# A change to a kernel

A Trainium2 kernel in raw Bass. Each change is traced through the code before it is run; then its result is given, and at the end why.

## The inputs

From the reference program:

~~~python
D_MODEL = 1024
BATCH = 1
SEQ = 512
DEPTH = 1
HEAD_DIM = 64
N_BRANCHES = 4
BRANCH_WIDTH = D_MODEL // 4
A_HEADS = BRANCH_WIDTH // HEAD_DIM
A_PATTERNS = ((128, 1), (512, 4), (2048, 16))
A_BLOCK = 128
B_HEADS = BRANCH_WIDTH // HEAD_DIM
B_LATENT = D_MODEL // 16
IDX_HEADS = 8
IDX_DIM = 32
TOPK_MAX = 256
TOPK_DIV = 4
Q_BLOCK = 128
C_HEADS = 4
C_KEY_DIM = 32
C_VAL_DIM = BRANCH_WIDTH // C_HEADS
C_GATE_RANK = 16
C_GATE_TAU = 16.0
C_CHUNK = 64
D_HEADS = 4
D_HEAD_SIZE = BRANCH_WIDTH // D_HEADS
D_DECAY_RANK = 16
D_ICLR_RANK = 16
D_GATE_RANK = 32
D_GN_EPS = 64e-5
D_IN_WIDTH = 3 * BRANCH_WIDTH + D_DECAY_RANK + D_ICLR_RANK + D_GATE_RANK
RPB_BUCKETS = 32
RPB_MAX_DIST = 2048
RPB_HEADS = A_HEADS + B_HEADS
MOE_GROUPS = 4
MOE_PER_GROUP = 8
MOE_EXPERTS = MOE_GROUPS * MOE_PER_GROUP
MOE_TOPK = 2
MOE_HIDDEN = 256
DN_ALPHA = (2 * DEPTH) ** 0.25
DN_BETA = (8 * DEPTH) ** -0.25
LN_EPS = 1e-5
IN_WIDTH = sum(w for _, w in IN_SPLITS)
DEPTH_2 = 2
GRID_W = 64
def setup_inputs(seed=0):
    out = dict(first_inputs(seed))
    for name, value in second_inputs(seed + 1).items():
        if name != "x":
            out[name + "_2"] = value
    return out
def setup_inputs(seed=0):
    import zlib
    import numpy as np
    out = dict(_drawn_inputs(seed))
    spreads = {}
    factors = {'b_kv_gain': 3.473,
     'c_norm_gain': 3.212,
     'd_w2': 3.517,
     'd_a0': 3.596,
     'd_k_k': 8.0,
     'd_k_a': 3.297,
     'd_gn_w': 4.162,
     'd_gn_b': 8.0,
     'router_g_bias': 6.278,
     'router_e_bias': 6.493,
     'norm_mem_g_2': 8.0,
     'ret_norm_g_2': 6.73,
     'pool_scale_2': 4.256,
     'na_q_norm_g_2': 8.0,
     'na_k_norm_g_2': 8.0,
     'na_rpb_2': 56.615,
     'mem_q_norm_g_2': 8.0,
     'mem_k_norm_g_2': 8.0,
     'norm_ffn_g_2': 2.965}
    for name, (base, spread) in spreads.items():
        noise = np.random.default_rng([zlib.crc32(name.encode()), seed]).standard_normal(out[name].shape)
        drawn = base * np.exp(spread * noise) if base else spread * noise
        out[name] = __import__('jax').numpy.asarray(drawn.astype(out[name].dtype))
    for name, factor in factors.items():
        out[name] = (out[name] * factor).astype(out[name].dtype)
    return out
~~~

## The kernel

This version passes the check below. Parts that the changes do not touch are left out, as marked.

~~~python
import math
from contextlib import ExitStack, contextmanager
import numpy as np
import concourse.bass as bass
from concourse import mybir
F32 = mybir.dt.float32
F32R = mybir.dt.float32r
ALU = mybir.AluOpType
ACT = mybir.ActivationFunctionType
AX = mybir.AxisListType
SEQ, D, FF, LAYERS, EXPERTS = 512, 1024, 2816, 2, 32
KT = D // 128
# ... lines 13 to 21 left out
FIRST_CHUNKS = 37
MOE_CHUNKS = 3
LAYER_CHUNKS = 66
# ... lines 25 to 28 left out
OVERFLOW = 2 * (-(-(2 * SEQ // (ROWS + 1)) // 2))
# ... lines 30 to 34 left out
RING = 17
# ... lines 36 to 40 left out
EARLY_CHUNKS = len(EARLY) // 2
# ... lines 42 to 48 left out
KEPT = CONST["up_same"]
# ... lines 50 to 59 left out
NA_TABLE = 60
class Kernel:
    def __init__(self, nc, dram):
        self.nc, self.dram, self.tensors = nc, dram, 0
        self.cleared_before, self.stages, self.together = ExitStack(), 0, None
class Order:
    def __init__(self, engine, sem):
        self.engine, self.sem, self.n = engine, sem, 0
# ... lines 68 to 71 left out
class Stream:
    def __init__(self, nc, ctx, dram):
        self.dram = dram
# ... lines 75 to 78 left out
        self.rounded = ctx.enter_context(nc.semaphore("w_rounded"))
        self.split = ctx.enter_context(nc.semaphore("w_split"))
        self.used = ctx.enter_context(nc.semaphore("w_used"))
        self.blocks = 0
# ... lines 83 to 97 left out
    def load(self, sp, upto=None):
# ... lines 99 to 123 left out
    def subtract(self, engine, upto=None):
# ... lines 125 to 146 left out
    def product(self, pe, out, moving, start, stop):
        hi, lo = self.take(pe)
        self.released(pe.matmul(out, hi, moving[0], start=start, stop=False))
        pe.matmul(out, hi, moving[1], start=False, stop=False)
        return pe.matmul(out, lo, moving[0], start=False, stop=stop)
# ... lines 152 to 160 left out
    with memory(k, w_hi=("r", SLOTS, CHUNK), w_lo=("r", SLOTS, CHUNK)) as (k.ws.hi, k.ws.lo):
        yield
@contextmanager
def halves_of_activations(k):
    with memory(k, xh=("r", KT, SEQ), xl=("r", KT, SEQ)) as (k.xh, k.xl):
        yield
class EarlyGates:
    def __init__(self, k, nc, ctx, first_chunk, tiles, banks, out):
# ... lines 169 to 173 left out
        self.rounded = ctx.enter_context(nc.semaphore("gate_rounded"))
        self.split = ctx.enter_context(nc.semaphore("gate_split"))
        self.blocks = self.n_copied = self.n_stored = self.n_rounded = self.n_split = 0
# ... lines 177 to 185 left out
    def prepare(self, act):
        for j in range(self.n_rounded, min(self.tiles, self.n_copied + 2)):
            act.wait_ge(self.loaded[j // 2 % 2], 16 * (j // 4 + 1))
            if j >= 2:
                act.wait_ge(self.made, j - 1)
            act.activation(self.hi[:, j % 2, :], self.part(j), ACT.Copy).then_inc(self.rounded, 1)
            self.n_rounded = j + 1
# ... lines 193 to 215 left out
        end = self.n_copied + n
# ... lines 217 to 232 left out
    def end(self, sp):
        assert self.n_stored == self.tiles
        for s in self.stored:
            sp.wait_ge(s, 8 * self.tiles)
# ... lines 237 to 244 left out
        with together(k, drained=drained), stage(k, *names) as out:
# ... lines 246 to 253 left out
def together(k, drained=False):
    nc = k.nc
    held, sems = ExitStack(), []
    with nc.Block(no_gpsimd_drain=not drained) as block:
        k.together = (block, held, sems)
        yield
        k.together = None
    k.cleared_before.close()
    k.cleared_before = held
    engines = (nc.sync, nc.scalar, nc.vector, nc.tensor, nc.gpsimd)
    for n, s in enumerate(sems):
        engines[n % len(engines)].sem_clear(s)
@contextmanager
def memory(k, **shapes):
    with ExitStack() as ctx:
        out = []
        for name, shape in shapes.items():
            dt = F32
            if shape[0] in ("r", "i"):
                dt, shape = (F32R if shape[0] == "r" else mybir.dt.int32), shape[1:]
            k.tensors += 1
            out.append(ctx.enter_context(k.nc.sbuf_tensor(f"{name}_{k.tensors}", [128, *shape], dt)))
        yield out[0] if len(out) == 1 else out
# ... lines 277 to 284 left out
        k.ws.load(sp, upto=1)
        k.ws.n_loaded = 1
# ... lines 287 to 329 left out
        k.ws.n_split = 1
    return names, dict(sync=sync, scalar=scalar, gpsimd=gpsimd, tensor=tensor, vector=vector)
def project(k, tiles, out, token_major, moving=None, n_moving=SEQ, first=None, aside=None, memory_aside=None,
            order=None, selection=None):
    ws = k.ws
# ... lines 335 to 435 left out
    with memory(k, nrm=((13 if mean else 4), n)) as b:
        yield b[:, 0:2, :], b[:, 0:3, :], b[:, 3, :], b[:, 4, :] if mean else None, b[:, 5:13, :] if mean else None
def norm_programs(k, src, gain, bias, eps, mean, buffers, hi=None, lo=None, out=None, n=SEQ, loads=()):
    ones = const(k, "ones")
    sq, y, rstd, mu, cent = buffers
# ... lines 441 to 471 left out
        act.activation(rstd, rstd, ACT.Exp, scale=-0.5).then_inc(rstd_ready, 1)
# ... lines 473 to 511 left out
    return names, dict(sync=sync, tensor_start=tensor_start, tensor=tensor, scalar=scalar, vector=vector)
def halve_programs(k, gain, wait_tile):
    names = ("tile_rounded", "tile_done")
    def scalar(act, t, tile_rounded, tile_done):
        wait_tile(act, t)
        act.activation(k.xh[:, t, :], k.res[:, t, :], ACT.Identity, scale=gain(t)).then_inc(tile_rounded, 1)
    def vector(dve, t, tile_rounded, tile_done):
        dve.wait_ge(tile_rounded, t + 1)
        dve.scalar_tensor_tensor(k.xl[:, t, :], k.res[:, t, :], gain(t), k.xh[:, t, :].bitcast(F32), ALU.mult,
                                 ALU.subtract).then_inc(tile_done, 1)
    return names, dict(scalar=scalar, vector=vector)
# ... lines 523 to 532 left out
    ws = k.ws
    late = [u for u in range(4 * KT) if u not in early]
    with memory(k, yh=("r", KT, SEQ), yl=("r", KT, SEQ), mh=("r", KT, SEQ), ml=("r", KT, SEQ), sig=(2, SEQ),
                part=(2, SEQ), ahead=(4, SEQ)) as (yh, yl, mh, ml, sig, part, ahead):
# ... lines 537 to 540 left out
        product_names, product = product_programs(k, KT, mh, ml, scale_residual,
                                                  [(len(late) + i) % 4 for i in range(2)])
# ... lines 543 to 680 left out
    ws = k.ws
    bank = [k.bank[b] for b in banks]
# ... lines 683 to 704 left out
    return names, dict(tensor=tensor, vector=vector)
# ... lines 706 to 720 left out
        act.activation(k.rstd, k.rstd, ACT.Exp, scale=-0.5).then_inc(rstd_ready, 1)
# ... lines 722 to 728 left out
    return names, dict(tensor=tensor, scalar=scalar, scalar_end=scalar_end, vector=vector)
# ... lines 730 to 741 left out
    with memory(k, att_p=(6, SEQ), att_s=(6, 4)) as (prob, small), \
# ... lines 743 to 892 left out
                    step(dve.tensor_tensor(y, y, kept["work"][:, p, :], ALU.mult))
# ... lines 894 to 911 left out
                            step(dve.tensor_tensor(p, b, u["bias"], ALU.add))
                            terms = p, u["select"]
                        dve.tensor_tensor_reduce(p, *terms, -u["scale"], LARGEST, ALU.add, ALU.min,
                                                 small[:, i % 6, 0:1]).then_inc(biased, 1)
# ... lines 916 to 946 left out
    return names, dict(loads=loads, loads_end=loads_end, scalar=scalar, tensor=tensor, vector=vector)
# ... lines 948 to 968 left out
        act.activation(total, total, ACT.Exp, scale=-0.5).then_inc(mem_rstd_ready, 1)
# ... lines 970 to 990 left out
    return names, dict(loads=loads, loads_end=loads_end, scalar=scalar, tensor=tensor, tensor_end=tensor_end,
                       vector=vector, vector_end=vector_end)
# ... lines 993 to 995 left out
    with memory(k, hn_sq=(2, SEQ), hn_r=(len(jobs), SEQ)) as (sq, r), \
# ... lines 997 to 1056 left out
    squares, rstd = ckv_work[:, 0, :], ckv_work[:, 1, :]
# ... lines 1058 to 1165 left out
    return names, dict(loads=loads, scalar=scalar, tensor=tensor, vector=vector)
# ... lines 1167 to 1178 left out
        return act.activation(tmp, tmp, ACT.Exp, scale=-1.0)
    def log(act):
        return act.activation(tmp, tmp, ACT.Ln, bias=k.eps[:, 3:4])
# ... lines 1182 to 1185 left out
        last = chunked(cum)[:, :, 63:64].to_broadcast([128, 8, 64])
# ... lines 1187 to 1189 left out
        act.activation(ki, cum, ACT.Exp, scale=-1.0)
# ... lines 1191 to 1197 left out
    return dict(tensor=tensor, absolute=absolute, least=least, exponent=exponent, log=log, sum=total, left=left,
                up_to=up_to, rest=rest, scale=scale)
def mixers_ab(k, pj, av, bias_dram, select, kvt, decays):
    yb = k.yb
    kvt = kvt.rearrange("p (t n) -> p t n", n=128)
    with memory(k, strips=(4, STRIP), moved=(SEQ,)) as (strips, moved):
# ... lines 1204 to 1219 left out
        for i, head in [(i, 2 * pair + half) for pair in range(4) for i in range(4) for half in range(2)]:
# ... lines 1221 to 1230 left out
            units.append(dict(q=q, keys=keys, n=n, scale=0.125, strip=head, values=values, pair=2 * b + h // 2,
                              bias=strips[:, head % 4, 384 - 128 * i:384 - 128 * i + n],
# ... lines 1233 to 1257 left out
    with memory(k, e_tmp=(SEQ,), kut=(4, 128), att=(4, 4, 128), st=(8, 256)) as (tmp, kut, att, st):
# ... lines 1259 to 1329 left out
def mixer_d(k, pj, av, cv, scratch):
# ... lines 1331 to 1345 left out
    with memory(k, tl=(SEQ,), zs=(2, 4)) as (tl, zs):
# ... lines 1347 to 1479 left out
    return dict(y=[k.yb[:, 6, :], k.yb[:, 7, :]], bonus=bonus, gate=ga, weight=lambda p: p1("gn_w", p),
                bias=lambda p: p1("gn_b", p), eps=k.eps[:, 2:3])
def delta_chunks(k, at, bt, kt, rt, vt, btt, ktt, zs, free):
    SETS, LAG = 15, 3
# ... lines 1484 to 1495 left out
    before = lambda c, n: SETS * (c // 2) + n
    taken_before = lambda c, n: len(on_vector) * (c // 2) + sum(m < n for m in on_vector)
    copied_before = lambda c, n: len(on_scalar) * (c // 2) + sum(m < n for m in on_scalar)
    with memory(k, d_own=(9, SEQ), d_r=(2, 256), d_u=(2, 256), d_z=(2, 64)) as (own, rr_all, uu_all, z), \
# ... lines 1500 to 1704 left out
def moe(k, gain1, bias1, gain2, bias2):
    ws = k.ws
    c0 = FIRST_CHUNKS - EARLY_CHUNKS
    expert0 = FIRST_CHUNKS
    assert ws.n_loaded == c0 and ws.n_split == c0 and ws.blocks == 16 * c0
    ws.skipped, ws.limit = EARLY_CHUNKS + EXPERTS * MOE_CHUNKS + LAYERS * MEM_CHUNKS, None
    ws.plan(0)
    ws.to_load = c0 + SLOTS
    ident, ones, up, numbers = const(k, "ident"), const(k, "ones"), const(k, "up"), const(k, "count")
# ... lines 1714 to 1716 left out
    with memory(k, ring=(RING - RELOADED - 4, CHUNK), work=(13 * SEQ,), xt=(3, KT * 128), xtm=(4, D),
# ... lines 1718 to 1763 left out
        squares = [work[:, D * n:D * n + D].rearrange("p (t n) -> p t n", n=128) for n in (2, 3)]
# ... lines 1765 to 1774 left out
        mem_out = [slots[n[1] % RING][:, 0:2 * SEQ] for n in mem_numbers]
        keys_bank, values_bank = (k.bank[6], k.bank[7]), (k.bank[3], k.bank[1])
        logit_rows = nrm[0:36, 6, :]
        halves = [slice(0, SEQ), slice(SEQ, 2 * SEQ)]
        tile = lambda t: slice(128 * t, 128 * t + 128)
# ... lines 1780 to 1785 stand in the diff
                engine.wait_ge(over_in[PASS_CHUNKS * (n % 2) + 2 * part + side], 16 * (n // 2 + 1))
            else:
                own = number(b, part, side)
                loads = sum(PASS_ORDER[c // PASS_CHUNKS][0] == "base" for c in range(own % RING, own + 1, RING))
                engine.wait_ge(chunk_in[own % RING], 16 * loads)
        def wait_used(engine, c):
            b, part = c // PASS_CHUNKS, c % PASS_CHUNKS // 2
            if part < 2:
                engine.wait_ge(g_used, 2 * b + part + 1)
            else:
                engine.wait_ge(y_ready, 2 * b + 2)
        def wait_released(engine, b, part, side):
            if number(b, part, side) >= RING:
                wait_used(engine, number(b, part, side) - RING)
        @block.sync
        def _(sp):
# ... lines 1802 to 1836 left out
            ws.to_load = c0 + SLOTS + 1
            ws.load(sp)
            sp.dma_start(k.par2[:, :], k.dram["params2"][0, :, :]).then_inc(params_in, 16)
# ... lines 1840 to 1846 stand in the diff
            weight_rows = ws.dram.rearrange("c p n -> (c p) n")
# ... lines 1848 to 1892 left out
        def _(pe):
# ... lines 1894 to 1980 left out
            def memory_keys(i, p):
# ... lines 1982 to 1985 left out
                if p:
                    last.then_inc(mem_ready, 1)
            def memory_values(i, q):
# ... lines 1989 to 1992 left out
                if q:
                    last.then_inc(mem_ready, 1)
# ... lines 1995 to 1999 left out
                memory_values(0, q)
# ... lines 2001 to 2013 stand in the diff
                    pe.wait_ge(y_low, PASSES)
                    pe.wait_ge(y_high, PASSES)
                if q == 1:
                    pe.wait_ge(mem_copied, 2)
                if q == 3:
                    pe.wait_ge(mem_copied, 3)
                for t in range(KT):
                    last = pe.transpose(k.bank[2 * q + t // 4][:, tile(t % 4)], xtm[:, q, tile(t)], ident)
# ... lines 2022 to 2033 stand in the diff
                act.wait_ge(rows_turned, n + 1)
                act.activation(xtm[:, n // 2, halves[n % 2]], k.bank[2 + n % 2][:, :], ACT.Copy).then_inc(rows_out, 1)
            def rows_low(b):
# ... lines 2037 to 2039 left out
                act.activation(xt[:, b % 3, halves[0]], k.bank[2][:, :], ACT.Copy).then_inc(x_low, 1)
            def y_out_low(b):
# ... lines 2042 to 2044 left out
                act.activation(y_rows[b % 2][:, 0:SEQ], k.bank[4][:, :], ACT.Copy).then_inc(y_low, 1)
# ... lines 2046 to 2048 left out
            act.activation(logit_rows, k.bank[4][0:36, :], ACT.Identity, bias=route_bias).then_inc(logits_copied, 1)
# ... lines 2050 to 2057 left out
            for u, c in enumerate(grid_order):
# ... lines 2059 to 2061 left out
                act.dma_start(k.grid_dram[:, SEQ * c:SEQ * c + SEQ], grid_rows[u][0:n_grid, :]).then_inc(grid_stored, 16)
# ... lines 2063 to 2073 left out
            def rows_to_features(q):
                act.wait_ge(back_turned, 2 * q + 1)
                for t in range(4):
# ... lines 2077 to 2098 stand in the diff
                act.wait_ge(rstd_done, 4 * q + 1)
                act.activation(rstd, rstd, ACT.Exp, scale=-0.5).then_inc(rstd_done, 1)
                act.wait_ge(rstd_done, 4 * q + 2)
                act.activation(shift, mean, ACT.Copy, scale=rstd).then_inc(rstd_done, 1)
                act.wait_ge(rstd_done, 4 * q + 3)
                act.activation(shift, shift, ACT.Copy, scale=-1.0).then_inc(rstd_done, 1)
                act.wait_ge(rstd_done, 4 * q + 4)
# ... lines 2106 to 2117 stand in the diff
            step = Order(dve, order)
# ... lines 2119 to 2213 left out
            blocks = numbers[:, 0:OVERFLOW].rearrange("p (b e) -> p b e", e=1).to_broadcast([128, OVERFLOW, 32])
# ... lines 2215 to 2245 left out
            def rows_to_features(q):
# ... lines 2247 to 2250 left out
                last.then_inc(res_ready2, 1)
            for q in range(4):
# ... lines 2253 to 2256 left out
                for half in range(2):
                    step(dve.bn_stats(stats[:, q, 6 * half:6 * half + 6], xtm[:, q, halves[half]]))
                dve.bn_aggr(moments[:, q, 0:2], stats[:, q, :]).then_inc(summed_y, 1)
# ... lines 2260 to 2266 stand in the diff
    assert ws.blocks == 16 * chunk0 and ws.to_split == chunk0 + 10
    heads = [(pj[:, T2[n] + p, :], par(g)) for n, g in (("nq", "naq"), ("nk", "nak"), ("mq", "memq")) for p in range(2)]
    heads.append((mk[:, :, :].rearrange("p a n -> p (a n)"), par("memk")))
    eighth = (0, 1, 4, 5)
    first_turn, last_turn = T2["rq"], T2["rq"] + 3
    tables = k.dram["tables"]
    at = 2 * SEQ + 2 * STRIP
    sq, r = k.yb[:, 0:2, :], k.yb[:, 2:4, :]
    cos, sin, turned = (k.yb[:, j, :] for j in (4, 5, 6))
    rotate, blk = const(k, "rotate"), const(k, "blk64")
# ... lines 2277 to 2286 stand in the diff
                   "pool_ready", "pool_product", "pool_scaled", "rows_ready", "rows_copied", "factors_turned",
                   "grid_in", "vector_order", *half_names) as (
                block, mats_in, mem_in, tables_in, strips_in, share_in,
                product_ready, product_copied, head_squared, head_summed, head_log, head_rstd, head_done,
                rotated, rotated_read, abs_ready, exp_ready, gamma_ready, powers_ready, decays_ready,
                pool_ready, pool_product, pool_scaled, rows_ready, rows_copied, factors_turned, grid_in, order,
# ... lines 2293 to 2300 stand in the diff
                    tables_in, 16)
                sp.dma_start(k.mats2[:, :], k.dram["mats2"][i, :, :]).then_inc(mats_in, 16)
                sp.dma_start(work[:, 0:2 * STRIP], tables[:, 2 * SEQ:at]).then_inc(strips_in, 16)
                ws.load(sp)
                for dst, src in grid_loads:
# ... lines 2306 to 2312 stand in the diff
            def _(pe):
# ... lines 2314 to 2319 left out
                def rotation(t):
                    pe.wait_ge(product_copied, t + 1)
# ... lines 2322 to 2325 left out
                for j in range(T2_TILES):
                    if j >= 4:
# ... lines 2328 to 2340 stand in the diff
                                                const(k, "ident"))
# ... lines 2342 to 2350 left out
                for m in range(2):
                    if m:
                        pe.wait_ge(product_copied, T2_TILES)
                    else:
                        pe.wait_ge(rotated_read, 4)
                    for t in range(KT):
# ... lines 2357 to 2363 left out
                        still = [(k.xh[:, t, 128 * q:128 * q + 128], k.xl[:, t, 128 * q:128 * q + 128]) for q in range(4)]
                        last = ws.product_tm(pe, [k.bank[4 - 4 * m + q][:, 0:256] for q in range(4)], still, 2, t == 0,
                                             t == KT - 1)
# ... lines 2367 to 2379 stand in the diff
                        if j >= 2:
# ... lines 2381 to 2383 left out
                        act.activation(sq[:, j % 2, :], heads[j][0], ACT.Square).then_inc(head_squared, 1)
                    if j == 0:
                        act.wait_ge(abs_ready, 1)
                        act.activation(lgam[:, 1, :], lgam[:, 1, :], ACT.Exp, scale=-1.0).then_inc(exp_ready, 1)
                        act.wait_ge(exp_ready, 1)
                        act.activation(lgam[:, 1, :], lgam[:, 1, :], ACT.Ln, bias=k.eps[:, 3:4]).then_inc(gamma_ready, 1)
                    if 1 <= j <= len(heads):
# ... lines 2391 to 2394 left out
                        if t in eighth:
                            act.activation(r[:, t % 2, :], k.bank[4 + t % 2][:, :], ACT.Ln, scale=1.0,
                                           bias=k.eps[:, 5:6]).then_inc(head_log, 1)
                        else:
                            act.activation(r[:, t % 2, :], k.bank[4 + t % 2][:, :], ACT.Ln, scale=1.0 / 64,
                                           bias=eps).then_inc(head_log, 1)
# ... lines 2401 to 2412 left out
            def _(dve):
# ... lines 2414 to 2437 left out
                def pool_sums(p):
# ... lines 2439 to 2446 left out
                    if p == 0:
# ... lines 2448 to 2461 stand in the diff
                        step(dve.tensor_scalar(lgam[:, 2, :], g, 0.0, None, ALU.min))
                    if j == 1:
                        dve.wait_ge(gamma_ready, 1)
                        step(dve.tensor_tensor(lgam[:, 2, :], lgam[:, 2, :], lgam[:, 1, :], ALU.subtract))
# ... lines 2466 to 2492 left out
    return dict(decays_ready=decays_ready, pool_scaled=pool_scaled, rows_copied=rows_copied, grid_in=grid_in)
# ... lines 2494 to 2497 left out
def retention(k, pj, rv, decays, prepared):
    with memory(k, wsc=(2, 4, SEQ)) as wsc:
        with stage(k, "scores_ready", "scores_used", "out_ready", "out_copied", "silu_done") as (
# ... lines 2501 to 2509 left out
            def _(pe):
                for t in range(10):
                    if t < 8:
                        p, j = divmod(t, 4)
                        if t == 0:
                            pe.wait_ge(prepared["pool_scaled"], 2)
                        if t >= 2:
                            pe.wait_ge(scores_used, 2 * t - 2)
                        for half in range(2):
                            rows = slice(64 * half, 64 * half + 64)
                            pe.matmul(score_bank(2 * t + half)[:, :], pj[rows, T2["rk"] + p, 128 * j:128 * j + 128],
                                      pj[rows, T2["rq"] + p, :], start=True, stop=True).then_inc(scores_ready, 1)
                    if t >= 2:
                        p, j = divmod(t - 2, 4)
                        if t == 2:
                            pe.wait_ge(prepared["rows_copied"], 2)
                        pe.wait_ge(scores_used, 2 * (t - 2) + 2)
                        for half in range(2):
                            rows = slice(64 * half, 64 * half + 64)
                            h = 2 * p + half
                            last = pe.matmul(out_bank(h)[rows, :], rv[:, j, 64 * h:64 * h + 64],
                                             wsc[:, half, j, :], start=j == 0, stop=j == 3)
                        last.then_inc(out_ready, 1)
            @block.vector
            def _(dve):
                dve.wait_ge(prepared["decays_ready"], 4)
                for u in range(16):
                    t, half = divmod(u, 2)
                    p, j = divmod(t, 4)
                    h = 2 * p + half
# ... lines 2540 to 2545 left out
                for p in range(2):
                    dve.wait_ge(out_ready, 4 * p + 4)
                    for half in range(2):
                        rows = slice(64 * half, 64 * half + 64)
                        dve.tensor_copy(k.yb[rows, p, :], out_bank(2 * p + half)[rows, :]).then_inc(out_copied, 1)
    return out_copied
def grid_bias_loads(bias, grid_dram, i):
    out = []
    for half in range(2):
        for h in range(4):
# ... lines 2556 to 2562 stand in the diff
            pj, rv, nv, mk, mv):
# ... lines 2564 to 2570 stand in the diff
                for q, h in order:
                    rows = slice(64 * (h % 2), 64 * (h % 2) + 64)
                    cols = slice(128 * q, 128 * q + 128)
                    b = bias[:, h, 7 - 2 * q:15 - 2 * q, :].rearrange("p r c -> p (r c)")
                    units.append(dict(q=pj[rows, T2["nq"] + h // 2, cols], keys=pj[rows, T2["nk"] + h // 2, :],
                                      n=SEQ, scale=1.0, bias=b, select=None, strip=None, rows=rows, cols=cols,
                                      values=[nv[:, j, 64 * h:64 * h + 64] for j in range(4)], pair=h // 2))
                for q, h in order:
                    rows = slice(64 * (h % 2), 64 * (h % 2) + 64)
                    cols = slice(128 * q, 128 * q + 128)
                    units.append(dict(q=pj[rows, T2["mq"] + h // 2, cols], keys=mk[rows, h // 2, :], n=256,
                                      scale=1.0, bias=None, select=None, strip=None, rows=rows, cols=cols,
                                      values=[mv[:, j, 64 * h:64 * h + 64] for j in range(2)], pair=2 + h // 2))
                attention(k, units, [k.yb[:, 4 + p, :] for p in range(4)],
                          work[:, :].rearrange("p (a n) -> p a n", n=SEQ), first_score_bank=4,
# ... lines 2586 to 2604 stand in the diff
    units = 4 * KT
    ffn_bank = lambda j, m: k.bank[4 + 2 * (j % 2) + m]
    with memory(k, ha=("r", nf, SEQ), hb=("r", nf, SEQ)) as (fh, fl):
        yh, yl, mh, ml = fh[:, 0:KT, :], fh[:, KT:2 * KT, :], fl[:, 0:KT, :], fl[:, KT:2 * KT, :]
        sig, part, silu = k.yb[:, 0:3, :], k.yb[:, 3:5, :], k.yb[:, 5:7, :]
# ... lines 2610 to 2623 left out
        root_names, root = root_programs(k, eps, part, k.bank[2])
# ... lines 2625 to 2628 left out
        with stage(k, "gate_ready", "gate_scaled", "sigmoid_ready", "branch_ready", "banks_free", "branch_rounded",
# ... lines 2630 to 2636 left out
            out_sems, root_sems, down_sems, end_sems, tile_sems, next_sems = (
                sems[e - n:e] for e, n in zip(ends, cuts))
            out_added, down_added = out_sems[2], down_sems[2]
            log_ready, rstd_ready = root_sems[3], root_sems[4]
            halves = halve_programs(k, gain, lambda engine, t: engine.wait_ge(out_added, t + 1))[1]
# ... lines 2642 to 2735 left out
            def _(dve):
# ... lines 2737 to 2778 left out
                if out is None:
                    dve.wait_ge(params_in, 16)
                for dt in range(KT):
                    down["vector"](dve, dt, *down_sems)
                    if out is None:
                        end_root["vector"](dve, dt, *end_sems)
                        next_halves["vector"](dve, dt, *next_sems)
    def sum_squares(pe):
        pe.wait_ge(log_ready, 1)
# ... lines 2788 to 2794 stand in the diff
    with stage(k) as (block,):
        @block.sync
        def _(sp):
            for c in (end + 1, end + 2):
                sp.wait_ge(ws.loaded[c % SLOTS], 16 * (c // SLOTS + 1))
def build(nc, dram):
    with ExitStack() as ctx:
        k = Kernel(nc, dram)
        ctx.callback(lambda: k.cleared_before.close())
        k.bank = [ctx.enter_context(nc.psum_tensor(f"bank{b}", [128, 512], F32)) for b in range(8)]
        k.ws = Stream(nc, ctx, dram["weights"])
        k.gathered = [ctx.enter_context(nc.semaphore(f"gathered{n}")) for n in range(3)]
        k.over_in = [ctx.enter_context(nc.semaphore(f"over_in{n}")) for n in range(2 * PASS_CHUNKS)]
        k.scattered = [ctx.enter_context(nc.semaphore(f"scattered{n}")) for n in range(2)]
        k.res, k.consts, k.par1, k.par2, k.mats1, k.mats2, k.eps = ctx.enter_context(memory(
            k, res=(KT, SEQ), consts=(KEPT,), par1=(P1_COLS,), par2=(P2_COLS,), mats1=(512,), mats2=(256,), eps=(6,)))
# ... lines 2811 to 2814 left out
        k.grid_dram = nc.dram_tensor("grid_bias", (LAYERS * NA_TABLE, 4096), F32, kind="Internal").ap()
# ... lines 2816 to 2821 left out
        k.ws.limit = PROJECT_CHUNKS
        k.rstd = k.mats1[:, 0:SEQ]
        with halves_of_activations(k), memory(k, yb=(KT, SEQ), first_consts=(CONSTS - KEPT,)) as (k.yb, k.first_consts):
# ... lines 2825 to 2850 left out
            gate_sems.close()
        with memory(k, before_halves=(RELOADED, CHUNK)) as k.before_halves:
# ... lines 2853 to 2864 stand in the diff
    return w.reshape(k // 128, 128, f // 128, 128).transpose(2, 0, 1, 3).reshape(-1, 128, 128)
# ... lines 2866 to 2882 left out
def weight_stream(v):
# ... lines 2884 to 2906 left out
    for l in range(LAYERS):
        w2 = v["w_in_2"][l]
        sec = [w2[:, 256 * n:256 * n + 256] for n in range(9)]
        rq, rk, rv, rg, pv, nq, nk, nv, mq = sec
# ... lines 2911 to 2962 left out
def layer_tables():
# ... lines 2964 to 2969 left out
    behind = np.maximum(384 + p - x, 0).astype(np.float32)
# ... lines 2971 to 3044 left out
def kernel(**inputs):
# ... lines 3046 to 3049 left out
    dram = {k: nc.dram_tensor(k, x.shape, F32, kind="ExternalInput").ap() for k, x in arrays.items()}
    dram["outT"] = nc.dram_tensor("outT", (128, 8, SEQ), F32, kind="ExternalOutput").ap()
# ... lines 3052 to 3055 left out
~~~

## The check

Each version is built for the chip and then run in the instruction-level simulator with its race detector on. The run must end, and the outputs must be finite and agree with the reference within bounds. A version can fail by a data race, a semaphore race, a deadlock, NaN or inf, wrong values, a read of memory that it has not written, or a refusal by the build. The simulator fills memory that was never written with NaN and refuses most reads of bytes that still belong to an earlier tile.

## Change 1, to the kernel above

~~~diff
--- before.py
+++ after.py
@@ -1780,6 +1780,44 @@
         side_rows = [slice(ROWS * s, ROWS * s + ROWS) for s in range(2)]
         columns_of = lambda t, side: slice(128 * t + ROWS * side, 128 * t + ROWS * side + ROWS)
         column = [n if kind == "base" else BASE_PASSES + n for kind, n in PASS_ORDER]
+        def square(act, q):
+            act.wait_ge(res_ready, q + 1)
+            act.wait_ge(res_ready2, q + 1)
+            if q >= 2:
+                act.wait_ge(square_used, q - 1)
+            act.activation(squares[q % 2], k.res[:, :, tile(q)], ACT.Square).then_inc(squared_rows, 1)
+        def memory_out(act, n):
+            i, part = divmod(n, 2)
+            act.wait_ge(mem_ready, n + 1)
+            act.activation(mem_out[i][:, halves[part]], (keys_bank, values_bank)[part][i][:, :], ACT.Copy).then_inc(
+                mem_copied, 1)
+        def sum_squares(pe, q):
+            pe.wait_ge(squared_rows, q + 1)
+            if q == 0:
+                pe.wait_ge(res_ready, 1)
+            for t in range(KT):
+                last = pe.matmul(k.bank[0][:, tile(q)], ones, squares[q % 2][:, t, :], start=t == 0, stop=t == KT - 1)
+            last.then_inc(square_used, 1)
+        def last_squares(act):
+            square(act, 3)
+            memory_out(act, 3)
+        def root_of_sum(act):
+            act.wait_ge(square_used, 4)
+            act.activation(k.rstd, k.bank[0][:, :], ACT.Ln, scale=1.0 / D, bias=k.eps[:, 1:2]).then_inc(log_ready, 1)
+            act.wait_ge(log_ready, 1)
+            act.activation(k.rstd, k.rstd, ACT.Exp, scale=-0.5).then_inc(log_ready, 1)
+        def wait_rows(engine, t):
+            if t == 0:
+                engine.wait_ge(params_in, 16)
+                engine.wait_ge(res_ready, 4)
+            if t == 4:
+                engine.wait_ge(res_ready2, 4)
+        def wait_memory(engine):
+            engine.wait_ge(mem_stored, 16 * LAYERS)
+        def wait_squares(engine):
+            engine.wait_ge(square_used, 4)
+        def wait_bank(engine):
+            engine.wait_ge(mem_copied, 2 * LAYERS)
         def wait_chunk(engine, b, part, side):
             kind, n = PASS_ORDER[b]
             if kind == "over":
@@ -1840,7 +1878,6 @@
             for i in range(LAYERS):
                 sp.wait_ge(mem_copied, 2 * i + 2)
                 sp.dma_start(k.kv_dram[i, :, :], mem_out[i]).then_inc(mem_stored, 16)
-            sp.wait_ge(params_in, 16)
             sp.wait_ge(mem_stored, 16 * LAYERS)
         @block.gpsimd
         def _(pool):
@@ -2001,13 +2038,6 @@
             pe.wait_ge(mem_in[1], 48)
             memory_keys(1, 0)
             behind = [lambda: memory_keys(1, 1), lambda: memory_values(1, 0), lambda: memory_values(1, 1)]
-            def sum_squares(q):
-                pe.wait_ge(squared_rows, q + 1)
-                if q == 0:
-                    pe.wait_ge(res_ready, 1)
-                for t in range(KT):
-                    last = pe.matmul(k.bank[0][:, tile(q)], ones, squares[q % 2][:, t, :], start=t == 0, stop=t == KT - 1)
-                last.then_inc(square_used, 1)
             for q in range(4):
                 pe.wait_ge(normed, q + 1)
                 if q == 0:
@@ -2022,12 +2052,11 @@
                     if t % 4 == 3:
                         last.then_inc(back_turned, 1)
                 if q:
-                    sum_squares(q - 1)
+                    sum_squares(pe, q - 1)
                 if q == 1:
                     pe.wait_ge(res_ready2, 1)
-                if q < 3:
-                    behind[q]()
-            sum_squares(3)
+                if q != 2:
+                    behind[min(q, 2)]()
         @block.scalar
         def _(act):
             def rows_back(n):
@@ -2077,22 +2106,12 @@
                     last = act.activation(k.res[:, t, tile(q)], k.bank[2 * q][:, tile(t)], ACT.Identity, scale=gain2(t),
                                           bias=bias2(t))
                 last.then_inc(res_ready, 1)
-                act.wait_ge(res_ready, q + 1)
-                act.wait_ge(res_ready2, q + 1)
-                if q >= 2:
-                    act.wait_ge(square_used, q - 1)
-                act.activation(squares[q % 2], k.res[:, :, tile(q)], ACT.Square).then_inc(squared_rows, 1)
-            def memory_out(n):
-                i, part = divmod(n, 2)
-                act.wait_ge(mem_ready, n + 1)
-                act.activation(mem_out[i][:, halves[part]], (keys_bank, values_bank)[part][i][:, :], ACT.Copy).then_inc(
-                    mem_copied, 1)
             act.preload_act_table_set("natural_log_exp_and_others")
-            memory_out(0)
-            memory_out(1)
+            memory_out(act, 0)
+            memory_out(act, 1)
             for q in range(4):
                 if q == 2:
-                    memory_out(2)
+                    memory_out(act, 2)
                 mean, rstd, shift = moments[:, q, 0:1], moments[:, q, 2:3], moments[:, q, 3:4]
                 act.wait_ge(summed_y, q + 1)
                 act.activation(rstd, moments[:, q, 1:2], ACT.Ln, bias=k.eps[:, 4:5]).then_inc(rstd_done, 1)
@@ -2106,12 +2125,8 @@
                 act.activation(xtm[:, q, :], xtm[:, q, :], ACT.Identity, scale=rstd, bias=shift).then_inc(normed, 1)
                 if q:
                     rows_to_features(q - 1)
+                    square(act, q - 1)
             rows_to_features(3)
-            memory_out(3)
-            act.wait_ge(square_used, 4)
-            act.activation(k.rstd, k.bank[0][:, :], ACT.Ln, scale=1.0 / D, bias=k.eps[:, 1:2]).then_inc(log_ready, 1)
-            act.wait_ge(log_ready, 1)
-            act.activation(k.rstd, k.rstd, ACT.Exp, scale=-0.5).then_inc(log_ready, 1)
         @block.vector
         def _(dve):
             norm["vector"](dve, *norm_sems)
@@ -2260,7 +2275,10 @@
                 if q:
                     rows_to_features(q - 1)
             rows_to_features(3)
-def prepare(k, i, par, eps, pj, rv, nv, mk, mv, work, lgam, rcol, grid_loads, merged=None):
+    return dict(rstd_ready=(log_ready, 2), sum_squares=lambda pe: sum_squares(pe, 3), last_squares=last_squares,
+                root=root_of_sum, wait_rows=wait_rows, wait_memory=wait_memory, wait_squares=wait_squares,
+                wait_bank=wait_bank, halves_done=None, first_bank=2)
+def prepare(k, i, par, eps, pj, rv, nv, mk, mv, work, lgam, rcol, grid_loads, before):
     ws = k.ws
     ws.plan(KT * T2_TILES + 4 * KT)
     chunk0 = ws.n_split - 1
@@ -2277,10 +2295,11 @@
     n_pad = SEQ + 16
     share = k.yb[:, 0:2, :]
     decays = decay_strips(k, pj, work)
+    product_bank = lambda j: k.bank[(j + before["first_bank"]) % 4]
     with memory(k, region=(4 * n_pad,)) as region:
         padded = region[:, 0:2 * n_pad].rearrange("p (a n) -> p a n", n=n_pad)
         sums = region[:, 2 * n_pad:4 * n_pad].rearrange("p (a n) -> p a n", n=n_pad)
-        half_names, halves = halve_programs(k, lambda t: par("mix", t), lambda engine, t: None)
+        half_names, halves = halve_programs(k, lambda t: par("mix", t), before["wait_rows"])
         with stage(k, "mats_in", "mem_in", "tables_in", "strips_in", "share_in",
                    "product_ready", "product_copied", "head_squared", "head_summed", "head_log", "head_rstd", "head_done",
                    "rotated", "rotated_read", "abs_ready", "exp_ready", "gamma_ready", "powers_ready", "decays_ready",
@@ -2293,8 +2312,7 @@
                 *half_sems):
             @block.sync
             def _(sp):
-                if merged:
-                    sp.wait_ge(merged["rstd_ready"], 1)
+                sp.wait_ge(*before["rstd_ready"])
                 sp.dma_start(mk[:, :, :].rearrange("p a n -> p (a n)"), k.kv_dram[i, :, 0:SEQ]).then_inc(mem_in, 16)
                 sp.dma_start(mv[:, :, :].rearrange("p a n -> p (a n)"), k.kv_dram[i, :, SEQ:2 * SEQ]).then_inc(mem_in, 16)
                 sp.dma_start(k.yb[:, 4:6, :], tables[:, 0:2 * SEQ].rearrange("p (a n) -> p a n", n=SEQ)).then_inc(
@@ -2306,7 +2324,7 @@
                     sp.dma_start(dst, src).then_inc(grid_in, 16)
             @block.gpsimd
             def _(pool):
-                if i == 0:
+                if not before["halves_done"]:
                     pool.wait_ge(half_sems[1], KT)
                 ws.subtract(pool)
             @block.tensor
@@ -2328,13 +2346,14 @@
                         pe.wait_ge(product_copied, j - 3)
                     for t in range(KT):
                         if j == 0:
-                            pe.wait_ge(merged["halves_done"] if merged else half_sems[1], t + 1)
-                        last = ws.product(pe, k.bank[j % 4][:, :], (k.xh[:, t, :], k.xl[:, t, :]), t == 0, t == KT - 1)
+                            pe.wait_ge(before["halves_done"] or half_sems[1], t + 1)
+                        last = ws.product(pe, product_bank(j)[:, :], (k.xh[:, t, :], k.xl[:, t, :]), t == 0, t == KT - 1)
                     last.then_inc(product_ready, 1)
-                    if merged and j == 0:
-                        merged["sum_squares"](pe)
-                    if merged and j == 1:
-                        pe.wait_ge(merged["rstd_ready"], 1)
+                    if j == 0:
+                        before["sum_squares"](pe)
+                    if j == 1:
+                        pe.wait_ge(*before["rstd_ready"])
+                        before["wait_bank"](pe)
                     if j == 2:
                         for q in range(4):
                             last = pe.transpose(k.bank[7][:, 128 * q:128 * q + 128], k.rstd[:, 128 * q:128 * q + 128],
@@ -2367,13 +2386,13 @@
                     last.then_inc(rows_ready, 1)
             @block.scalar
             def _(act):
-                act.preload_act_table_set("natural_log_exp_and_others")
-                if i == 0:
+                if not before["halves_done"]:
                     for t in range(KT):
                         halves["scalar"](act, t, *half_sems)
+                before["last_squares"](act)
                 ws.round(act, chunk0 + 1)
-                if merged:
-                    merged["root"](act)
+                before["root"](act)
+                before["wait_memory"](act)
                 for j in range(T2_TILES):
                     if j < len(heads):
                         act.wait_ge(product_copied, j + 1)
@@ -2448,14 +2467,14 @@
                         dve.wait_ge(share_in, 16)
                     step(dve.tensor_tensor(sums[:, p, 0:SEQ], sums[:, p, 0:SEQ], share[:, p, :], ALU.mult))
                     dve.tensor_tensor(sums[:, p, 0:SEQ], sums[:, p, 0:SEQ], pv, ALU.subtract).then_inc(pool_ready, 1)
-                if i == 0:
+                if not before["halves_done"]:
                     for t in range(KT):
                         halves["vector"](dve, t, *half_sems)
-                if merged:
-                    dve.wait_ge(merged["rstd_ready"], 1)
+                dve.wait_ge(*before["rstd_ready"])
+                before["wait_memory"](dve)
                 for j in range(T2_TILES):
                     dve.wait_ge(product_ready, j + 1)
-                    dve.tensor_tensor(pj[:, j, :], k.bank[j % 4][:, :], k.rstd, ALU.mult).then_inc(product_copied, 1)
+                    dve.tensor_tensor(pj[:, j, :], product_bank(j)[:, :], k.rstd, ALU.mult).then_inc(product_copied, 1)
                     if j == 0:
                         step(dve.tensor_scalar(lgam[:, 0, :], g, -1.0, None, ALU.mult))
                         dve.tensor_tensor(lgam[:, 1, :], lgam[:, 0, :], g, ALU.max).then_inc(abs_ready, 1)
@@ -2556,7 +2575,7 @@
             src = bass.AP(tensor=grid_dram.tensor, offset=(NA_TABLE * i + 15 * h) * 4096, ap=[[64, 64], [4096, 15], [1, 64]])
             out.append((bias[64 * half:64 * half + 64, h, half:half + 15, :], src))
     return out
-def mix(k, i, merged):
+def mix(k, i, before, between):
     par = lambda n, j=0: k.par2[:, P2[n] + j:P2[n] + j + 1]
     eps = k.eps[:, 1:2]
     with memory(k, pj2=(T2_TILES, SEQ), rv=(4, 256), nv=(4, 256), mk=(2, 256), mv=(2, 256)) as (
@@ -2564,7 +2583,8 @@
         with memory(k, work=(2048,), lgam=(3, 8), rcol=(4,)) as (work, lgam, rcol):
             with memory(k, na_bias=(4, 16, 64)) as bias:
                 prepared = prepare(k, i, par, eps, pj, rv, nv, mk, mv, work, lgam, rcol,
-                                   grid_bias_loads(bias, k.grid_dram, i), merged)
+                                   grid_bias_loads(bias, k.grid_dram, i), before)
+                between()
                 retained = retention(k, pj, rv, decay_strips(k, pj, work), prepared)
                 units = []
                 order = [(q, 2 * pair + half) for pair in range(2) for q in range(4) for half in range(2)]
@@ -2586,19 +2606,27 @@
                           biases_in=(prepared["grid_in"], 128),
                           kept=dict(ready=(retained, 4), rows=[k.yb[:, p, :] for p in range(2)], gain=lambda p: par("ret", p), eps=eps,
                                     gate=lambda p: pj[:, T2["rg"] + p, :], work=pj[:, T2["pv"]:T2["pv"] + 2, :]))
-def layers(k, c0):
+def layers(k, first_mixer_end):
     col = lambda n: lambda t: k.par2[:, P2[n] + t:P2[n] + t + 1]
     def end(i):
         out = k.dram["outT"] if i == LAYERS - 1 else None
-        merged = merge_and_feed_forward(k, col("ffn"), col("mix"), k.eps[:, 1:2], k.dram["params2"][i + 1, :, :], out)
-        assert k.ws.blocks == 16 * (c0 + (i + 1) * LAYER_CHUNKS)
-        return merged
-    with together(k):
-        mix(k, 0, None)
-    for i in range(1, LAYERS):
-        with together(k):
-            mix(k, i, end(i - 1))
-    end(LAYERS - 1)
+        return merge_and_feed_forward(k, col("ffn"), col("mix"), k.eps[:, 1:2], k.dram["params2"][i + 1, :, :], out)
+    with ExitStack() as joint:
+        joint.enter_context(together(k, drained=True))
+        before = first_mixer_end()
+        def close():
+            joint.pop_all().close()
+            joint.enter_context(together(k))
+        with halves_of_activations(k), memory(k, layer_yb=(KT, SEQ)) as k.yb:
+            c0 = k.ws.blocks // 16
+            mix(k, 0, before, close)
+            close()
+            for i in range(1, LAYERS):
+                mix(k, i, end(i - 1), lambda: None)
+                close()
+            end(LAYERS - 1)
+            assert k.ws.blocks == 16 * (c0 + LAYERS * LAYER_CHUNKS)
+    return c0
 def merge_and_feed_forward(k, gain, next_gain, eps, next_params, out):
     ws = k.ws
     nf = FF // 128
@@ -2788,7 +2816,9 @@
         end_root["tensor"](pe, *end_sems)
     def root_of_sum(act):
         end_root["scalar_end"](act, *end_sems)
-    return dict(halves_done=next_sems[1], rstd_ready=end_sems[4], sum_squares=sum_squares, root=root_of_sum)
+    nothing = lambda *_: None
+    return dict(halves_done=next_sems[1], rstd_ready=(end_sems[4], 1), sum_squares=sum_squares, last_squares=nothing,
+                root=root_of_sum, wait_rows=nothing, wait_memory=nothing, wait_bank=nothing, first_bank=0)
 def drain_weights(k, c0):
     ws = k.ws
     end = c0 + LAYERS * LAYER_CHUNKS
@@ -2853,12 +2883,8 @@
             pass
         ctx.enter_context(halves_of_weights(k))
         par = lambda n, j: k.par1[:, P1[n] + j:P1[n] + j + 1]
-        moe(k, lambda t: par("ln_g", t), lambda t: par("ln_b", t), lambda t: par("ln_g", 8 + t),
-            lambda t: par("ln_b", 8 + t))
-        ctx.enter_context(halves_of_activations(k))
-        c0 = k.ws.blocks // 16
-        with memory(k, layer_yb=(KT, SEQ)) as k.yb:
-            layers(k, c0)
+        c0 = layers(k, lambda: moe(k, lambda t: par("ln_g", t), lambda t: par("ln_b", t), lambda t: par("ln_g", 8 + t),
+                                   lambda t: par("ln_b", 8 + t)))
         drain_weights(k, c0)
 def fm_blocks(w):
     k, f = w.shape
~~~

### Trace

1. Hunks in order.
- moe helpers: `square`, `memory_out`, `sum_squares`, `last_squares`, `root_of_sum` and four `wait_*` closures. They touch `squares` in `work`, `mem_out` in `slots`, `k.bank[0]`, `k.rstd`, and `squared_rows`, `square_used`, `mem_copied`, `log_ready`.
- moe sync: drops `sp.wait_ge(params_in, 16)`.
- moe tensor: `sum_squares(3)` leaves the stage; `behind[2]` moves from q=2 to q=3.
- moe scalar: `square` runs for q=0..2 only; `memory_out(3)`, square 3 and the root leave.
- moe returns a dict; `prepare` takes `before`, with `product_bank(j) = k.bank[(j + first_bank) % 4]`.
- prepare engines: `merged` tests become `before[...]` calls, with a `wait_bank` at j=1 and a `wait_memory` on scalar and vector.
- `mix(k, i, before, between)`: `between()` runs after `prepare` and before `retention`.
- `layers`: one `ExitStack` holds a `together`; `close()` ends it and opens another. moe and the first `prepare` share a block.
- merge's returned dict and build's call are adapted.

2. New names. `squares`, `mem_out`, `keys_bank`, `values_bank`, `halves` and `tile` are defined above the helpers; the semaphore names served the removed inline code. `wait_squares` is returned but no printed line calls it. The keys that prepare reads from merge's dict (`halves_done`, `rstd_ready`, `sum_squares`, `last_squares`, `root`, `wait_rows`, `wait_memory`, `wait_bank`, `first_bank`) are all present, so no KeyError.

3. Does the reordered moe tail deadlock? Scalar at q=1: `normed` reaches 2, then `rows_to_features(0)`, then `square(0)`. Tensor at q=1 waits `normed` 2 and `mem_copied` 2, transposes, then waits `squared_rows` 1, which arrives. At q=2 scalar `memory_out(2)` waits `mem_ready` 3, given by `memory_keys(1, 1)` at tensor q=0. At q=3 scalar `square(2)` waits `square_used` 1, given at tensor q=1. Tensor q=3 waits `mem_copied` 3 and `squared_rows` 3, both supplied, then issues `memory_values(1, 1)`, giving `mem_ready` 4. No cycle here.

4. Does the tail in prepare deadlock? Scalar: eight halves, with `res_ready` 4 and `res_ready2` 4; then `square(3)` waits `square_used` 2; `memory_out(3)` waits `mem_ready` 4; `ws.round`; root waits `square_used` 4. Tensor: product j=0 needs `half_sems[1]` up to 8, then `sum_squares(pe, 3)` waits `squared_rows` 4 and brings `square_used` to 4. Root raises `log_ready` to 2, opening tensor at j=1, vector and sync. Scalar's `wait_memory` needs `mem_stored` 32; sync stores after `mem_copied` 4, already issued. This completes, given that chunk0's halves are ready (the lines are left out).

5. Banks. Products go j=0 → bank 2, j=1 → 3, j=2 → 0, j=3 → 1. Tile transposes: q=0 used 0/1, q=1 used 2/3, q=3 used 6/7. Banks 2/3 were read before `res_ready` and `res_ready2` reached 4, which the halves require. Bank 0 is read by the first activation of root; `log_ready` 2 at j=1 precedes product 2. Bank 1 holds `values_bank[1]`; `wait_bank` asks for `mem_copied` 4 before products 2 and 3. Bank 7 at j=2 was released by `res_ready2` 4. These close.

6. Memory aliasing. moe's `ring` and `work` are freed on the way out and `xh`, `xl`, `yb`, `pj2` come over bytes of theirs in the same block. `pj` writes wait for `log_ready` 2 and `mem_stored`; sync's loads wait for `log_ready` 2 too, which implies all squares are consumed. `xh` and `xl` are written earlier, before square 3 and perhaps while `memory_values(1, 1)` reads its chunk. Whether those bytes are distinct depends on `RELOADED` and `slots`, both left out. This stays open and carries no verdict.

7. Parameters: sync lost its `params_in` wait, but `wait_rows` at t=0 on scalar has `engine.wait_ge(params_in, 16)` before `par("mix", t)` is read; vector follows through `tile_rounded`. Closed.

8. What does `close()` do between `prepare` and `retention`? It runs `joint.pop_all().close()`, which resumes `together` after its `yield`: `k.together = None`, the Block ends, `k.cleared_before.close()`, `k.cleared_before = held`, then `for n, s in enumerate(sems): engines[n % len(engines)].sem_clear(s)`. The list `sems` belongs to this together. `stage`'s body is left out, but that list and `held` can only be filled by stages, and moe's and prepare's stages are the ones run within it.

9. Are any of those semaphores used afterwards? `prepare` returns `dict(decays_ready=..., pool_scaled=..., rows_copied=..., grid_in=...)`. After `close()`, `retention` issues, in the new block:
- tensor, t=0: `pe.wait_ge(prepared["pool_scaled"], 2)`;
- tensor, t=2: `pe.wait_ge(prepared["rows_copied"], 2)`;
- vector, first: `dve.wait_ge(prepared["decays_ready"], 4)`.
Attention then waits `biases_in=(prepared["grid_in"], 128)`. Every increment of these was issued in prepare's programs, in the block that has ended. Retention's tensor and vector programs only increment `scores_ready`, `out_ready`, `out_copied` and its own names.

10. Did the old code have this clear? Earlier `with together(k): mix(k, 0, None)` kept prepare, retention and attention in one block, so counts survived until all had waited. Now `decays_ready` goes 4 → 0 and `pool_scaled` 2 → 0 by `sem_clear`. Layer 1 passes `lambda: None`, so only layer 0 meets this.

11. Could the wait slip past before the clear? The clears are spread over five engines and each engine does its own share before the next block. Vector goes through all its clears, about a fifth of the list, before waiting for `decays_ready`; the engine clearing `decays_ready` does so at the matching or an earlier place in its share. Tensor is similar for `pool_scaled`. So the clear normally lands first and the wait sees 0. If a wait did pass first, clear and wait would be unordered, a semaphore race. `cleared_before` keeps the semaphores allocated one more block but does not retain their values. The later waits, `rows_copied` 2 and `grid_in` 128, come long after the clears and would hang in any case.

12. Other `close()` calls: the one after `mix(k, 0, ...)` precedes `end(0)`, for which no printed line carries a mix semaphore. `end(0)` and `prepare` for layer 1 share a together, so `end_sems` and `next_sems` are live. `before`'s semaphores are last used inside prepare, before the clear.

13. Weighing: the clear of prepare's semaphores before retention waits on them is a fault on every schedule. It should show as retention's vector and tensor programs waiting for ever on zeroed counts. The neighbouring reading is a semaphore race reported on the unordered clear. The aliasing of `xh` in step 6 is only possible and would be met earlier if real. The forecast is a hang in layer 0's retention.

Verdict before the run: it deadlocks (chance of passing: 4 in 100).

### Result

The version failed with a semaphore race.

~~~text
SemaphoreRace: SP (I-9756) clears semaphore 128:grid_in_13 from 128 to 0 but is not ordered after these increments of it, which may then land after it:
  SP (I-8719) (incremented it to 16)
  SP (I-8720) (incremented it to 32)
  SP (I-8721) (incremented it to 48)
  SP (I-8722) (incremented it to 64)
  SP (I-8723) (incremented it to 80)
  SP (I-8724) (incremented it to 96)
  SP (I-8725) (incremented it to 112)
  SP (I-8726) (incremented it to 128)
~~~

## Trying a fix

Steps 8 to 10 found this fault. The message's grid_in_13 is prepare's grid_in: eight grid_loads bring it to 128, only attention waits for it, and close() clears it first. The repair must await 128 inside prepare's block and drop the later waits on cleared counts.

~~~diff
--- before.py
+++ after.py
@@ -2323,4 +2323,5 @@
                 for dst, src in grid_loads:
                     sp.dma_start(dst, src).then_inc(grid_in, 16)
+                sp.wait_ge(grid_in, 128)
             @block.gpsimd
             def _(pool):
@@ -2531,5 +2532,5 @@
                     if t < 8:
                         p, j = divmod(t, 4)
-                        if t == 0:
+                        if t == 0 and prepared:
                             pe.wait_ge(prepared["pool_scaled"], 2)
                         if t >= 2:
@@ -2541,5 +2542,5 @@
                     if t >= 2:
                         p, j = divmod(t - 2, 4)
-                        if t == 2:
+                        if t == 2 and prepared:
                             pe.wait_ge(prepared["rows_copied"], 2)
                         pe.wait_ge(scores_used, 2 * (t - 2) + 2)
@@ -2552,5 +2553,6 @@
             @block.vector
             def _(dve):
-                dve.wait_ge(prepared["decays_ready"], 4)
+                if prepared:
+                    dve.wait_ge(prepared["decays_ready"], 4)
                 for u in range(16):
                     t, half = divmod(u, 2)
@@ -2585,5 +2587,6 @@
                 prepared = prepare(k, i, par, eps, pj, rv, nv, mk, mv, work, lgam, rcol,
                                    grid_bias_loads(bias, k.grid_dram, i), before)
-                between()
+                if between():
+                    prepared = None
                 retained = retention(k, pj, rv, decay_strips(k, pj, work), prepared)
                 units = []
@@ -2604,5 +2607,5 @@
                 attention(k, units, [k.yb[:, 4 + p, :] for p in range(4)],
                           work[:, :].rearrange("p (a n) -> p a n", n=SEQ), first_score_bank=4,
-                          biases_in=(prepared["grid_in"], 128),
+                          biases_in=(prepared["grid_in"], 128) if prepared else (retained, 4),
                           kept=dict(ready=(retained, 4), rows=[k.yb[:, p, :] for p in range(2)], gain=lambda p: par("ret", p), eps=eps,
                                     gate=lambda p: pj[:, T2["rg"] + p, :], work=pj[:, T2["pv"]:T2["pv"] + 2, :]))
@@ -2618,4 +2621,5 @@
             joint.pop_all().close()
             joint.enter_context(together(k))
+            return True
         with halves_of_activations(k), memory(k, layer_yb=(KT, SEQ)) as k.yb:
             c0 = k.ws.blocks // 16
~~~

The sync wait orders all eight increments before the clear. In layer 0 the end of the block then stands in for the four waits, and attention gets retention's live count of 4 in place of grid_in; layer 1 keeps its waits. The left-out use of biases_in likely accepts any semaphore and count. The main risk is a second fault hidden so far, such as another uncollected DMA count or the aliasing of step 6. A pass is the likelier outcome. Chance of passing: 74 in 100.

The patched version passed the check.

The pass confirms that the waits as patched suffice in the simulator; the patched version was not run on a chip. "Steps 8 to 10 found this fault" is too much: they found waits on cleared counts, while the message is about unordered increments. No run tested the dropped waits alone. Layer 1 also gets SP's wait, though attention still waits there; `(retained, 4)` rests on left-out lines. The change is kept whole.

## Why change 1 failed

The rule, from the message: a semaphore clear must be ordered after every increment it wipes. Change 1's `between()` ends the block and reaches `engines[n % len(engines)].sem_clear(s)` with no printed wait on `grid_in` behind it.

The increments and the clear stand on one engine, SP, but the Trainium skill's DMA page says that only the full semaphore count shows that data has landed. SP's issue order therefore does not order the clear after DMA increments, and the message shows that the block end did not either. The count already read its full value, so the objection is to ordering. Before the change, attention shared the block and waited for 128 ahead of the clear.

A chip could be harmed: a late increment would land on a cleared semaphore. The failing version would also wait on counts already cleared, a second fault that no run showed; the `prepared = None` and `if prepared` edits remove those waits.

The trace in hindsight. Step 9 is true as written but stops short. It lists `grid_in` and says that every increment was "issued in prepare's programs, in the block that has ended", and no step then asks whether those increments had landed. For all four semaphores, `grid_in` among them, the trace found a second fault, waits on cleared counts; the patched version does not have it.

Step 11 asked whether a wait could pass before the clear, never whether an increment could land after it. Step 13 is the false step: it forecast the hang, and kept a semaphore race only as a "neighbouring reading". The race it had in mind was between clear and wait, not between clear and increment. The order of the code shows otherwise: `sem_clear` is reached before the waits that would hang for good, so an unordered clear is met before any hang. Looking for a wait on `grid_in` between its `then_inc` and `close()` would have shown none in the printed lines.

To carry over. When a block boundary that clears semaphores is added or moved earlier, check for each one both that no later wait needs its count and that the clear is ordered after every increment of it; for the increments of a DMA that SP issued, as here, the end of the block is not enough, and a wait for the full count ahead of the clear is.
